# A change to a kernel

A Trainium2 kernel in Tile for eight cores. Each change is traced through the code before it is run; then its result is given, and at the end why.

## The inputs

From the reference program:

~~~python
D_MODEL = 1024
BATCH = 1
SEQ = 512
DEPTH = 2
CHUNK = 64
N_META = 16
D_FF = 2816
N_BRANCH = 3
BRANCH_W = 512
RW_HEADS = 8
RW_HEAD = 64
RW_LORA_W = 64
RW_LORA_A = 64
RW_LORA_G = 128
RW_COLS = 3 * BRANCH_W + RW_LORA_W + RW_LORA_A + RW_LORA_G
RW_GN_EPS = 64e-5
ML_HEADS = 4
ML_HEAD = 128
ML_CONV = 4
ML_CHUNK = 64
ML_COLS = 4 * BRANCH_W + 2 * ML_HEADS
DSA_HEADS = 8
DSA_HEAD = 64
DSA_LATENT = 128
IDX_HEADS = 8
IDX_HEAD = 64
TOPK_MAX = 256
QBLOCK = 128
DSA_COLS = BRANCH_W + DSA_LATENT + IDX_HEADS * IDX_HEAD + IDX_HEAD + IDX_HEADS
GATE_COLS = N_BRANCH * D_MODEL
N_IN = RW_COLS + ML_COLS + DSA_COLS + GATE_COLS
NORM_EPS = 1e-6
kernel_name = "hybrid_rwkv7_mlstm_dsa_macaron_encoder"
_drawn_inputs = setup_float32
def setup_float32(seed: int = 0) -> dict:
    key = jax.random.key(0)
    ks = iter(jax.random.split(key, 32))
    f32 = jnp.float32
    def nrm(shape, scale):
        return jax.random.normal(next(ks), shape, f32) * scale
    return {
        "x": nrm((BATCH, SEQ, D_MODEL), 1.0),
        "meta_tokens": nrm((N_META, D_MODEL), 1.0),
        "norm_gain": 1.0 + nrm((DEPTH, 6, D_MODEL), 0.02),
        "ffn_w_in": nrm((DEPTH, 2, D_MODEL, 2 * D_FF), D_MODEL ** -0.5),
        "ffn_w_out": nrm((DEPTH, 2, D_FF, D_MODEL), D_FF ** -0.5),
        "w_in": nrm((DEPTH, D_MODEL, N_IN), D_MODEL ** -0.5),
        "rw_mu": jax.random.uniform(next(ks), (DEPTH, RW_COLS), f32),
        "rw_w0": jnp.linspace(-6.5, -1.5, BRANCH_W, dtype=f32) + nrm((DEPTH, BRANCH_W), 0.1),
        "rw_w_up": nrm((DEPTH, RW_LORA_W, BRANCH_W), RW_LORA_W ** -0.5),
        "rw_a0": nrm((DEPTH, BRANCH_W), 0.1),
        "rw_a_up": nrm((DEPTH, RW_LORA_A, BRANCH_W), RW_LORA_A ** -0.5),
        "rw_g_up": nrm((DEPTH, RW_LORA_G, BRANCH_W), RW_LORA_G ** -0.5),
        "rw_k_k": 0.85 + nrm((DEPTH, BRANCH_W), 0.02),
        "rw_k_a": 1.0 + nrm((DEPTH, BRANCH_W), 0.02),
        "rw_r_k": nrm((DEPTH, RW_HEADS, RW_HEAD), 0.1),
        "rw_gn_gain": 1.0 + nrm((DEPTH, BRANCH_W), 0.02),
        "rw_gn_bias": nrm((DEPTH, BRANCH_W), 0.02),
        "ml_conv_w": nrm((DEPTH, ML_CONV, 2 * BRANCH_W), ML_CONV ** -0.5),
        "ml_conv_b": nrm((DEPTH, 2 * BRANCH_W), 0.02),
        "ml_i_bias": nrm((DEPTH, ML_HEADS), 0.1),
        "ml_f_bias": jnp.linspace(3.0, 6.0, ML_HEADS, dtype=f32) + nrm((DEPTH, ML_HEADS), 0.1),
        "ml_norm_gain": 1.0 + nrm((DEPTH, BRANCH_W), 0.02),
        "dsa_kv_norm": 1.0 + nrm((DEPTH, DSA_LATENT), 0.02),
        "dsa_w_uk": nrm((DEPTH, DSA_HEADS, DSA_HEAD, DSA_LATENT), DSA_HEAD ** -0.5),
        "dsa_w_uv": nrm((DEPTH, DSA_HEADS, DSA_LATENT, DSA_HEAD), DSA_LATENT ** -0.5),
        "w_branch": nrm((DEPTH, N_BRANCH, BRANCH_W, D_MODEL), BRANCH_W ** -0.5),
        "w_out": nrm((DEPTH, D_MODEL, D_MODEL), D_MODEL ** -0.5),
    }
def setup_float32(seed=0):
    import zlib
    import numpy as np
    out = dict(_drawn_inputs(seed))
    spreads = {}
    factors = {'rw_k_k': 3.073,
     'rw_gn_gain': 2.938,
     'ml_conv_b': 2.812,
     'ml_i_bias': 64.0,
     'ml_norm_gain': 2.836,
     'dsa_kv_norm': 3.766}
    for name, (base, spread) in spreads.items():
        noise = np.random.default_rng([zlib.crc32(name.encode()), seed]).standard_normal(out[name].shape)
        drawn = base * np.exp(spread * noise) if base else spread * noise
        out[name] = __import__('jax').numpy.asarray(drawn.astype(out[name].dtype))
    for name, factor in factors.items():
        out[name] = (out[name] * factor).astype(out[name].dtype)
    return out
def setup_inputs():
    return {k: jnp.asarray(v).astype(jnp.bfloat16) for k, v in setup_float32(0).items()}
~~~

## The kernel

This version passes the check below. Parts that the changes do not touch are left out, as marked.

~~~python
import contextlib
import math
import ml_dtypes
import numpy as np
import concourse.bass as bass
from concourse import mybir
F32 = mybir.dt.float32
BF16 = mybir.dt.bfloat16
F16 = mybir.dt.float16
AF = mybir.ActivationFunctionType
OP = mybir.AluOpType
AX = mybir.AxisListType.X
ALL8 = ("core_a", "core_b", "hbm")
GROUPS = [list(range(8))]
L = 2
D = 1024
T = 528
NM = 16
FF = 352
RWC = 1792
MLC = 2056
DSC = 1224
# ... lines 23 to 25 left out
C = 88
NEG = -1.0e30
# ... lines 28 to 66 left out
    for hf in range(2):
# ... lines 68 to 75 left out
def kernel(tc, ins, outs):
    nc = tc.nc
    V, S, G, PE = nc.vector, nc.scalar, nc.gpsimd, nc.tensor
# ... lines 79 to 93 left out
    def pool(name, bufs, **kw):
        p = tc.tile_pool(name=name, bufs=bufs, **kw)
        pools.append(p)
        return p.__enter__()
# ... lines 98 to 101 left out
    sp = pool("sp", 3)
    ps = pool("ps", 1, space=bass.MemoryType.PSUM)
    def W(name="W"):
        return ps.tile([128, 1024], F32, tag="P", name=name, bufs=2)
    def bank(tag, name, shape=(128, 512), dt=F32):
        return ps.tile(list(shape), dt, tag=tag, name=name, bufs=2)
    def A(name="A"):
        return bank("R", name)
    def Dk(name="D"):
        return bank("D", name)
    def mm(o, l, r, st=True, sp_=True):
        return PE.matmul(o, l, r, start=st, stop=sp_, skip_group_check=True)
    phase = {"pre": None, "last": [], "name": None}
    def table(name):
        if phase["name"] == name:
            return
        phase["name"] = name
        with contextlib.ExitStack() as st:
            for x in phase["last"]:
                st.enter_context(tc.issue_after(x))
            phase["pre"] = tc.keep_in_program_order(S.preload_act_table_set(name)).ins
        phase["last"] = []
    def act(*a, **k):
        with tc.issue_after(phase["pre"]):
            r = S.activation(*a, **k)
        phase["last"].append(r.ins)
        return r
    def bc(a, shape, axis):
        return a.unsqueeze(axis).broadcast_to(shape)
    hrow = ap.tile([128, D], BF16, tag="fD", name="hrow")
    cb = cp.tile([128, carr.shape[1]], BF16, name="cb")
    nc.scalar.dma_start(out=hrow[0:64, :], in_=ins["x"][0, :, :])
    nc.scalar.dma_start(out=hrow[64:66, :], in_=ins["meta_tokens"][:, :])
    nc.scalar.dma_start(out=cb[:], in_=cdram[:])
    def cn(n):
        o, w = coff[n]
        return cb[:, o:o + w]
    ident, ones, bd = cn("ident"), cn("ones"), cn("bd")
    idf = cp.tile([128, 128], F32, name="idf")
    id16 = cp.tile([128, 128], F16, name="id16")
    V.tensor_copy(id16[:], ident)
    onerow = cp.tile([128, 128], F32, name="onerow")
    V.memset(onerow[:], 1.0)
    reset = cp.tile([128, 264], BF16, name="reset")
    kbias = cp.tile([128, 264], BF16, name="kbias")
    def load_consts():
        nc.sync.dma_start(out=idf[:], in_=idd[:])
        for hf in range(2):
            nc.sync.dma_start(out=kbias[64 * hf:64 * hf + 64, :],
                              in_=kbd[bass.ds(pid, 1), hf, :].broadcast_to([64, 264]))
    NR = 72
    vcs = [cp.tile([128, NR], F32, name=f"vc{l}") for l in range(L)]
    vc1s = [cp.tile([128, NR], F32, name=f"vc1{l}") for l in range(L)]
    vchs = [cp.tile([128, NR], F32, name=f"vch{l}") for l in range(L)]
    def fin_vectors(l, vr, o, n):
        vps = ps.tile([128, 128], BF16, tag="R", name="vps", bufs=2)
        PE.transpose(vps[:, 0:n], vr[0:n, :], ident[0:n, 0:n])
        c = slice(o, o + n)
        V.tensor_copy(vcs[l][:, c], vps[:, 0:n])
        G.tensor_scalar(vc1s[l][:, c], vcs[l][:, c], -1.0, 1.0, OP.mult, OP.add)
        G.tensor_scalar(vchs[l][:, c], vcs[l][:, c], 0.5, None, OP.mult)
    def load_gains(l, q):
        vr = ap.tile([48, 128], BF16, tag="mlw0", name=f"vg{l}")
        q.dma_start(out=vr[:], in_=ins["norm_gain"][l].rearrange("i (k p) -> (i k) p", p=128))
        return vr
    def load_vectors(l):
        vr = ap.tile([24, 128], BF16, tag="mlw1", name=f"vr{l}")
# ... lines 169 to 193 left out
    def hold(tile, U):
        if U is not None:
            G.tensor_copy(tile, U[0:1, U[:].shape[1] - 1, 0, 0, 0:1])
    def load_wi(l, j, U=None):
        wi = wp.tile([128, 8, 2 * FF], BF16, name="wi")
        src = ins["ffn_w_in"][l, j].rearrange("(k p) c -> p k c", p=128)
        hold(wi[0:1, 0, 0:1], U)
        hold(wi[0:1, 0, FF:FF + 1], U)
        nc.sync.dma_start(out=wi[:, :, 0:FF], in_=src[:, :, bass.ds(pid * FF, FF)])
        nc.sync.dma_start(out=wi[:, :, FF:], in_=src[:, :, bass.ds(pid * FF + 8 * FF, FF)])
        return wi
    def load_wo(l, j, U=None):
        wo = wp.tile([128, 3, D], BF16, name="wo")
        so = ins["ffn_w_out"][l, j]
        hold(wo[0:1, 0, 0:1], U)
        hold(wo[0:1, 2, 0:1], U)
        nc.sync.dma_start(out=wo[:, 0:2, :], in_=so[0:256, :].rearrange("(k p) c -> p k c", p=128))
        nc.sync.dma_start(out=wo[0:96, 2, :], in_=so[256:352, :])
        return wo
    def load_mix(l, w, U):
        src = ins["w_in"][l].rearrange("(k p) c -> p k c", p=128)
        rw = w1.tile([128, 8, 512], BF16, name="w_rw")
# ... lines 216 to 225 left out
        ds = w1.tile([128, 8, 256], BF16, name="w_ds")
# ... lines 227 to 231 left out
        dq = w1.tile([128, 8, 1032], BF16, name="w_dq")
# ... lines 233 to 237 left out
        ml = w1.tile([128, 8, 448], BF16, name="w_ml")
# ... lines 239 to 245 left out
    def load_mix2(l, w, U):
        dma = nc.sync.dma_start
        src = ins["w_in"][l].rearrange("(k p) c -> p k c", p=128)
        gt = w1.tile([128, 8, 384], BF16, name="w_gt")
# ... lines 250 to 253 left out
        up = w1.tile([128, 320], BF16, name="w_up")
# ... lines 255 to 261 left out
    def load_mix3(l, w, U):
        dma = nc.sync.dma_start
        uk = w1.tile([128, 4, 128], BF16, name="w_uk")
# ... lines 265 to 267 left out
        uv = w1.tile([128, 8, 64], BF16, name="w_uv")
        dma(out=uv[:], in_=ins["dsa_w_uv"][l].rearrange("h c d -> c h d"))
        w["uv"] = uv
        br = w1.tile([128, 20, 128], BF16, name="w_br")
# ... lines 272 to 278 left out
        ow = w1.tile([128, D], BF16, name="w_ow")
        dma(out=ow[:], in_=ins["w_out"][l])
        w["ow"] = ow
    h = cp.tile([128, 8, 66], F32, name="h")
    def rsqrt_act(dst, src, scale, eps, shape=None):
        act(dst, src, AF.Ln, bias=eps_ap(eps), scale=scale)
        act(dst, dst, AF.Exp, scale=-0.5)
    eps_tiles = {}
    def eps_ap(v):
        if v not in eps_tiles:
            t = cp.tile([128, 1], F32, name=f"eps{len(eps_tiles)}")
            V.memset(t[:], v)
            eps_tiles[v] = t
        return eps_tiles[v][:]
    def colsum66(halves):
        sq = ap.tile([128, 8, 66], BF16, tag="sq0", name="sq")
        ss = A("ss")
        for a in range(2):
            S.activation(sq[:, 4 * a:4 * a + 4, :], halves[a], AF.Square)
            for m in range(4 * a, 4 * a + 4):
                mm(ss[:, 0:66], ones, sq[:, m, :], m == 0, m == 7)
        return ss
    def hh_(a):
        return h[:, 4 * a:4 * a + 4, :]
    def prenorm(l, gi, pair):
        ss = colsum66([hh_(0), hh_(1)])
        rstd = ap.tile([128, 66], F32, name="rstd")
        rsqrt_act(rstd[:], ss[:, 0:66], 1.0 / D, 1e-6)
        table("silu_and_others")
        hg = ap.tile([128, 8, 66], F32, tag="fC", name="hg")
        V.tensor_tensor(hg[:], h[:], bc(vcs[l][:, 8 * gi:8 * gi + 8], [128, 8, 66], 2), OP.mult)
        n = 2 if pair else 1
        uo = sp.tile([128, n, 8, 66], F16, tag="uo", name="uo", bufs=1)
        U = sp.tile([128, 2 * n, 8, 4, 66], F16, tag="U", name="U", bufs=1)
# ... lines 313 to 332 left out
        return uo, U
    def proj(o, U, wf, M, n=None):
        n = n or U[:].shape[1] // 2
        for d, a, b in ((slice(512, 1024), 0, 64), (slice(496, 512), 64, 66)):
            for v in range(n):
                for k in range(8):
                    mm(o[0:M, d], wf(k), U[:, 2 * v + k // 4, :, k % 4, a:b], v == 0 and k == 0, v == n - 1 and k == 7)
        return o[0:M, 496:1024]
    def out_proj(lhs, rhs, ks, scale, full=False):
# ... lines 342 to 344 left out
        NP = 4
        rcv = sp.tile([128, NP, 8, 2, 66], dt, tag="U", name="rcv", bufs=1)
        nslot = 2 if full else NP
        src = sp.tile([128, nslot, 8, 2, 66], dt, tag="src", name="src", bufs=1)
# ... lines 349 to 372 left out
        if full:
            fs = ap.tile([128, 8, 66], F32, tag="fD", name="fs")
# ... lines 375 to 385 left out
    def postnorm(f, gcol):
        ss = colsum66(f)
        rstd = ap.tile([128, 66], F32, name="rstd")
        rsqrt_act(rstd[:], ss[:, 0:66], 1.0 / D, 1e-6)
        t = ap.tile([128, 8, 66], F32, tag="fB", name="nt")
        for a in range(2):
            V.tensor_tensor(t[:, 4 * a:4 * a + 4, :], f[a], bc(gcol[:, 4 * a:4 * a + 4], [128, 4, 66], 2), OP.mult)
        for a in range(2):
            c = slice(4 * a, 4 * a + 4)
            V.tensor_tensor(t[:, c, :], t[:, c, :], bc(rstd[:], [128, 4, 66], 1), OP.mult)
            V.tensor_tensor(h[:, c, :], h[:, c, :], t[:, c, :], OP.add)
    def ffn(l, j, wi, wo, U, post, mid=None):
        pair = U[:].shape[1] == 4
        hT = sp.tile([128, 3, T], F16, tag="hT", name="hT", bufs=1)
        hL = ap.tile([128, 3, T], F16, tag="Praw", name="hL") if pair else None
        offs = [(0, 128), (128, 128), (256, 96)]
        for i, (o0, M) in enumerate(offs):
            gp = proj(W("gp"), U, lambda k: wi[:, k, o0:o0 + M], M)
            sg = ap.tile([128, T], F32, tag=["fA", "fB"][i % 2], name="sg")
# ... lines 405 to 417 left out
    def mixer(l, w, uo, U, hp):
        nv = U[:].shape[1] // 2
        vc, vc1, vch = vcs[l], vc1s[l], vchs[l]
        def col(i, lo=0, hi=128):
            return vc[lo:hi, i:i + 1]
        Praw = ap.tile([128, 4, T + 1], F16, name="Praw")
        V.memset(Praw[:, :, 0:1], 0.0)
        grow = ap.tile([128, T], F32, name="grow")
        rowb = ap.tile([128, T], F32, name="rowb")
        rwt = w["rw"]
        for i in range(4):
            M = 97 if i == 2 else 128
# ... lines 430 to 438 left out
        sh = ap.tile([128, 2, 4, 128], F16, name="sh")
# ... lines 440 to 442 left out
        def shifted(i, c0, K=128, M=64):
            o = A("shf")
            for hf in range(2):
                for a in range(2):
                    mm(o[64 * hf:64 * hf + 64, 0:264], sh[0:K, a, i, c0:c0 + 64],
                       Praw[0:K, i, 1 - a + 264 * hf:1 - a + 264 * hf + 264], a == 0, a == 1)
            return o[:, 0:264]
        HL = [128, 264]
        def ht(name, dt=F32, tag=None):
            return ap.tile(HL, dt, name=name, tag=tag or name)
# ... lines 453 to 465 left out
        sgl = ap.tile([128, 2, 264], F16, name="sgl")
        for hf in range(2):
# ... lines 468 to 474 left out
        for hf in range(2):
# ... lines 476 to 513 left out
        kt = ht("kt")
# ... lines 515 to 517 left out
        bb = ht("bb")
# ... lines 519 to 523 left out
        kp = ht("kp")
        V.tensor_tensor(kp[:], kn[:], wi_[:], OP.mult)
        rt = ht("rt")
# ... lines 527 to 540 left out
        def cs(c):
            return slice(64 * (c // 3), 64 * (c // 3) + 64), slice((c % 3) * C, (c % 3) * C + C)
        prio_rw = tc.cur_priority
        dst_, dq = w["ds"], w["dq"]
        nat = proj(W("kip"), U, lambda k: dst_[:, k, 128:256], 128)
        kix = ap.tile([128, 2, T], F16, name="kix")
# ... lines 547 to 558 left out
        qT = [ap.tile([128, 4, 66], F16, name="qT0")]
        S.activation(qT[0][:], qps[0][:, :, 0:66], AF.Copy)
        if hp:
            qT.append(ap.tile([128, 4, 66], F16, name="qT1"))
            V.tensor_tensor(qT[1][:], qps[0][:, :, 0:66], qT[0][:], OP.subtract)
        QS = ap.tile([128, 4, 2, 64], F16, name="QS")
# ... lines 565 to 569 left out
        for hf in range(2):
# ... lines 571 to 574 left out
        wab = ap.tile([128, 8], F32, name="wab")
        S.activation(wab[:], wi_ps[:, 0:8], AF.Abs)
        wsg = ap.tile([128, 8], F32, name="wsg")
        S.activation(wsg[:], wi_ps[:, 0:8], AF.Sign)
        acc = kbias[:]
        for hh in range(8):
# ... lines 581 to 585 left out
            rl = sp.tile(HL, F32, name="rl", bufs=2)
            S.activation(rl[:], o[:, 0:264], AF.Relu, scale=wab[:, hh:hh + 1])
            sc = ap.tile(HL, F32, name="sc") if hh == 0 else sc
            V.scalar_tensor_tensor(sc[:], rl[:], wsg[:, hh:hh + 1], acc, OP.mult, OP.add)
            acc = sc[:]
        top = ap.tile([128, 128], F32, name="top")
        wk = ap.tile(HL, F32, name="wk")
# ... lines 593 to 598 left out
        topb = ap.tile([64, 128], F32, name="topb")
        V.tensor_copy(topb[:], top[64:128, :])
        V.tensor_tensor(top[0:64, :], topb[:, ::-1], top[0:64, :], OP.max)
        thr = ap.tile([128, 1], F32, name="thr")
        V.tensor_reduce(thr[0:64, :], top[0:64, :], AX, OP.min)
        V.tensor_copy(thr[64:128, :], thr[0:64, :])
        mneg = ap.tile(HL, BF16, name="mneg")
# ... lines 606 to 609 left out
        conv = ap.tile([128, 8, 128], F16, name="conv")
        for j in range(8):
            G.tensor_scalar(conv[:, j, :], ident, vc[:, 59 + j:60 + j], None, OP.mult)
        qk = []
        for i in range(2):
            raw = ap.tile([128, T + 3], F16, name=f"qkraw{i}")
# ... lines 616 to 626 left out
            z = ap.tile([128, T], F16, name=f"qk{i}")
            act(z[:], o[:, 0:528], AF.Silu, bias=col(67 + i))
            qk.append(z)
        nat = proj(W("vp"), U, lambda k: mlt[:, k, 256:384], 128)
        vT = ap.tile([128, T], F16, tag="qkraw0", name="vT")
        S.activation(vT[:], nat, AF.Copy)
        nat = proj(W("op"), U, lambda k: mlt[:, k, 384:448], 64)
        og = ap.tile([64, T], F16, name="og")
        act(og[:], nat, AF.Tanh, scale=0.5)
        V.tensor_scalar(og[:], og[:], 0.5, 0.5, OP.mult, OP.add)
        gt = w["gt"]
        tg = sp.tile([128, 3, T], F16, tag="hT", name="tg", bufs=1)
        for g in range(3):
            nat = proj(W("gtp"), U, lambda k: gt[:, k, 128 * g:128 * g + 128], 128, 1)
            act(tg[:, g, :], nat, AF.Tanh, scale=0.5)
        table("natural_log_exp_and_others")
        with tc.high_priority(offset=tc.cur_priority - prio_rw):
            def gram(a, b, masks):
                res = [ap.tile([C, 6, C], F16, tag=n[2] if len(n) > 2 else "g_" + n[0], name="g_" + n[0]) for n in masks]
                for hf in range(2):
                    v = A("gr").rearrange("p (c t) -> p c t", t=128)
                    for c in range(3 * hf, 3 * hf + 3):
                        pr, fr = cs(c)
                        mm(v[0:C, c % 3, 0:C], a[pr, fr], b[pr, fr])
                    for n, o in zip(masks, res):
                        V.tensor_tensor(o[:, 3 * hf:3 * hf + 3, :], v[0:C, 0:3, 0:C],
                                        bc(cn(n[1])[0:C, :], [C, 3, C], 1), OP.mult)
                return res
            (nT,) = gram(bb, kt, [("nT", "up22")])
            n_, l44, l88 = gram(kt, bb, [("n", "lo22"), ("l44", "lo44"), ("l88", "lo88")])
            id6 = bc(ident[0:C, 0:C], [C, 6, C], 1)
            X = ap.tile([C, 6, C], F16, name="X0")
            V.tensor_tensor(X[:], nT[:], id6, OP.add)
            a_, b2 = nT, n_
            def mm6(dst, l, r, extra=None, eng=0):
                for hf in range(2):
                    v = A("w6").rearrange("p (c t) -> p c t", t=128)
                    for c in range(3 * hf, 3 * hf + 3):
                        mm(v[0:C, c % 3, 0:C], l[:, c, :], r[:, c, :], True, extra is None)
                        if extra is not None:
                            mm(v[0:C, c % 3, 0:C], ident[0:C, 0:C], extra[:, c, :], False, True)
                    if (hf + eng) % 2 == 0:
                        V.tensor_copy(dst[:, 3 * hf:3 * hf + 3, :], v[0:C, 0:3, 0:C])
                    else:
                        S.activation(dst[:, 3 * hf:3 * hf + 3, :], v[0:C, 0:3, 0:C], AF.Copy)
            for i in range(4):
                na = ap.tile([C, 6, C], F16, name=f"pa{i % 2}")
                nb = ap.tile([C, 6, C], F16, name=f"pb{i % 2}")
# ... lines 675 to 679 left out
                X = ap.tile([C, 6, C], F16, name=f"X{1 + i % 2}")
                mm6(X, b2, Xo, Xo)
            XT = ap.tile([C, 6, C], F16, tag="pb1", name="XT")
# ... lines 683 to 687 left out
            for i, lo in enumerate([l44, l88]):
                Z = ap.tile([C, 6, C], F16, tag="pb0", name="Z")
                mm6(Z, lo, X)
                Xn = ap.tile([C, 6, C], F16, tag=["X0", "pa0"][i], name=f"Xm{i}")
                mm6(Xn, XT, Z, X)
                if i == 0:
                    XTn = ap.tile([C, 6, C], F16, tag="pa1", name="XTm")
                    mm6(XTn, Z, XT, XT, eng=1)
                    XT = XTn
                X = Xn
            (akk,) = gram(kp, kt, [("akk", "strict", "g_nT")])
            (ark,) = gram(kp, rt, [("ark", "incl", "g_n")])
            (arb,) = gram(bb, rt, [("arb", "incl")])
            tks = []
            rhs = ap.tile([C, 6, 128], F16, name="rhspq")
            for i, src in enumerate([v_sb, kt16, kpe, nbe]):
                o = rhs if i == 1 else ap.tile([C, 6, 64], F16, name=f"tok{i}")
# ... lines 705 to 716 left out
            PQ = ap.tile([C, 6, 128], F16, name="PQ")
# ... lines 718 to 726 left out
            PT = ap.tile([128, 3, C], F16, name="PT")
            S.activation(PT[:], pt_ps[:, 0:3, 0:C], AF.Copy)
            dwc = ap.tile([128, 3, 64], F32, name="dwc")
# ... lines 730 to 735 left out
            MT = ap.tile([128, 3, 64], F16, name="MT")
# ... lines 737 to 742 left out
            NN = ap.tile([128, 3, 64], F32, name="NN")
            S.activation(NN[0:64, 1:3, :], n_ps[0:64, 1:3, :], AF.Copy)
            S.activation(NN[64:128, :, :], n_ps[64:128, 0:3, :], AF.Copy)
            SS = ap.tile([128, 6, 64], F16, name="SS")
# ... lines 747 to 758 left out
            nU = ap.tile([C, 6, 64], F16, name="nU")
# ... lines 760 to 785 left out
            pay = ap.tile([128, 2, 264], F16, name="pay")
            V.tensor_tensor(pay[:, 0, :], yc[:], gate[:], OP.mult)
        nat = proj(W("ckvp"), U, lambda k: dst_[:, k, 0:128], 128)
        csq = ap.tile([128, T], BF16, tag="sq0", name="csq")
        S.activation(csq[:], nat, AF.Square)
        craw = ap.tile([128, T], F32, tag="fD", name="craw")
        V.tensor_scalar(craw[:], nat, col(70), None, OP.mult)
        cs_ps = W("csps")
        mm(cs_ps[:, 0:512], ones, csq[:, 0:512])
        mm(cs_ps[:, 512:528], ones, csq[:, 512:528])
        crs = ap.tile([128, T], F32, tag="fE", name="crs")
        rsqrt_act(crs[:], cs_ps[:, 0:T], 1.0 / 128, 1e-6)
        ckT = ap.tile([128, T], F16, name="ckT")
        ckl = None
        if hp:
            V.tensor_tensor(craw[:], craw[:], crs[:], OP.mult)
            S.activation(ckT[:], craw[:], AF.Copy)
            ckl = ap.tile([128, T], F16, name="ckl")
            V.tensor_tensor(ckl[:], craw[:], ckT[:], OP.subtract)
        else:
            V.tensor_tensor(ckT[:], craw[:], crs[:], OP.mult)
        ck_ps = bank("D", "ckps", (128, 8, 128), F16)
        for b in range(6):
            PE.transpose(ck_ps[0:C, b, :], ckT[:, C * b:C * b + C], id16[:])
        ckt = ap.tile([C, 6, 128], F16, name="ckt")
        S.activation(ckt[:], ck_ps[0:C, 0:6], AF.Copy)
        uk = w["uk"]
        qlx = ap.tile([128, 8, 64], F16, name="qlx")
        qll = ap.tile([128, 8, 64], F16, name="qll") if hp else None
        qlm = ap.tile([128, 8, 2], F16, name="qlm")
        for a in range(2):
            ql_ps = Dk("qlps").rearrange("p (h t) -> p h t", t=128)
            po = slice(64 * a, 64 * a + 64)
            for i in range(4):
                for v, q_ in enumerate(qT):
                    mm(ql_ps[:, i, 0:66], uk[po, i, :], q_[po, i, :], v == 0, v == len(qT) - 1)
            c = slice(4 * a, 4 * a + 4)
            S.activation(qlx[:, c, :], ql_ps[:, :, 0:64], AF.Copy, scale=0.125)
            if hp:
                V.scalar_tensor_tensor(qll[:, c, :], ql_ps[:, :, 0:64], 0.125, qlx[:, c, :], OP.mult, OP.subtract)
            S.activation(qlm[:, c, :], ql_ps[:, :, 64:66], AF.Copy, scale=0.125)
        mx = ap.tile([128, 8], F32, name="mx")
# ... lines 828 to 834 left out
        mxb = ap.tile([64, 8], F32, name="mxb")
        V.tensor_copy(mxb[:], mx[64:128, :])
        V.tensor_tensor(mxb[:], mxb[:], mx[0:64, :], OP.max)
        dmx = ap.tile([128, 8, 64], BF16, name="dmx")
# ... lines 839 to 843 left out
        nm = ap.tile([16, 2], F32, name="nm")
        V.tensor_reduce(nm[:, 0:1], lm[0:16, 0:16], AX, OP.max, negate=True)
        pm = ap.tile([16, 16], F32, name="pm")
        act(pm[:], lm[0:16, 0:16], AF.Exp, bias=nm[:, 0:1], accum_out=nm[:, 1:2])
        V.reciprocal(nm[:, 1:2], nm[:, 1:2])
        pmb = ap.tile([16, 16], F16, name="pmb")
# ... lines 850 to 852 left out
        pms = ap.tile([16, 16], F16, name="pms")
        V.tensor_copy(pms[:], pmt[0:16, :])
        pT = sp.tile([C, 6, 512], F16, tag="src", name="pT", bufs=1)
# ... lines 856 to 866 left out
        olt = ap.tile([128, 8, 66], F16, name="olt")
# ... lines 868 to 873 left out
        rdn = ap.tile([128, 512], F32, tag="fD", name="rdn")
# ... lines 875 to 886 left out
        payd = ap.tile([128, 4, 66], F16, name="payd")
        S.activation(payd[:], yd[:, :, 0:66], AF.Copy)
        fg, ig = grow[64:65, :], grow[96:97, :]
        ra, rF = grow[0:1, :], grow[32:33, :]
        rg, rM = rowb[0:1, :], rowb[32:33, :]
        S.activation(ra, fg, AF.Abs)
        act(ra, ra, AF.Exp, scale=-1.0)
        act(ra, ra, AF.Ln, bias=eps_ap(1.0)[0:1])
        V.scalar_tensor_tensor(ra, fg, 0.0, ra, OP.min, OP.subtract)
        V.tensor_tensor_scan(rF, onerow[0:1, 0:1].broadcast_to([1, T]), ra, 0.0, OP.mult, OP.add)
        V.tensor_tensor(rg, ig, rF, OP.subtract)
        V.tensor_tensor_scan(rM, rg, rg, 0.0, OP.max, OP.max)
        V.tensor_tensor(rF, rF, rM, OP.add)
        act(rF, rF, AF.Exp, scale=-1.0)
        gc_ps = W("gcps")
        for b in range(5):
            n = 128 if b < 4 else 16
            mm(gc_ps[0:n, b:b + 1], rowb[0:1, 128 * b:128 * b + n], onerow[0:1, 0:1])
        gcol = ap.tile([128, 5], F32, name="gcol")
        lsc = -0.5 * math.log(128.0)
        V.tensor_scalar(gcol[:, 0:4], gc_ps[:, 0:4], lsc, None, OP.add)
        V.tensor_scalar(gcol[0:16, 4:5], gc_ps[0:16, 4:5], lsc, None, OP.add)
        mb = W("mb")
        for a0, a1 in ((0, 512), (512, 528)):
            mm(mb[:, a0:a1], onerow[32:33, 0:128], rowb[32:33, a0:a1])
        mbs = ap.tile([128, T], F32, tag="fA", name="mbs")
        V.tensor_copy(mbs[:], mb[:, 0:T])
        em_ps = W("emps")
        for a0, a1 in ((0, 512), (512, 528)):
            mm(em_ps[:, a0:a1], onerow[32:33, 0:128], grow[32:33, a0:a1])
        ems = ap.tile([128, T], F32, tag="fB", name="ems")
        S.activation(ems[:], em_ps[:, 0:T], AF.Copy)
        vt_ps = bank("P", "vtps", (128, 16, 128), F16)
        for b in range(5):
            n = 128 if b < 4 else 16
            PE.transpose(vt_ps[0:n, b, :], vT[:, 128 * b:128 * b + n], id16[:])
        vtok = ap.tile([128, 5, 128], F16, name="vtok")
        V.tensor_copy(vtok[:, 0:4, :], vt_ps[:, 0:4, :])
        V.memset(vtok[:, 4, :], 0.0)
        V.tensor_copy(vtok[0:16, 4, :], vt_ps[0:16, 4, :])
        wts = []
        for b in range(5):
            n = 128 if b < 4 else 16
            j0 = 128 * b
            s_ps = W("sps")
            if j0 < 512:
                mm(s_ps[0:n, j0:512], qk[1][:, j0:j0 + n], qk[0][:, j0:512])
            mm(s_ps[0:n, 512:528], qk[1][:, j0:j0 + n], qk[0][:, 512:528])
            e = sp.tile([128, T], F16, name="mle", bufs=2)
            act(e[0:n, j0:], mbs[0:n, j0:], AF.Exp, scale=-1.0, bias=gcol[0:n, b:b + 1])
            wt_ = ap.tile([128, T - j0], F16, name=f"mlw{b}")
            if b == 4:
                V.memset(wt_[:], 0.0)
            V.scalar_tensor_tensor(wt_[0:n, :], e[0:n, j0:], 128.0 ** -0.5, s_ps[0:n, j0:528], OP.min, OP.mult)
            G.tensor_tensor(wt_[0:n, 0:n], wt_[0:n, 0:n], cn("caus")[0:n, 0:n], OP.mult)
            wts.append(wt_)
        num = W("num")
        den = W("den")
        for dst, lf in ((num, lambda b, n: vtok[0:n, b, :]), (den, lambda b, n: ones[0:n, :])):
            for b in range(4):
                j0 = 128 * b
                mm(dst[:, j0:512], lf(b, 128), wts[b][:, 0:512 - j0], b == 0, b == 3)
            for b in range(5):
                n = 128
                j0 = 128 * b
                mm(dst[:, 512:528], lf(b, n), wts[b][0:n, 512 - j0:528 - j0], b == 0, b == 4)
        dab = ap.tile([128, T], F32, tag="fC", name="dab")
        S.activation(dab[:], den[:, 0:T], AF.Abs)
        V.tensor_tensor(dab[:], dab[:], ems[:], OP.max)
        S.activation(dab[:], dab[:], AF.Square, scale=1e-3)
        nsq = ap.tile([128, T], BF16, tag="sq1", name="nsq")
        S.activation(nsq[:], num[:, 0:T], AF.Square)
        nq_ps = W("nqps")
        mm(nq_ps[:, 0:512], ones, nsq[:, 0:512])
        mm(nq_ps[:, 512:528], ones, nsq[:, 512:528])
        V.scalar_tensor_tensor(dab[:], nq_ps[:, 0:T], 1.0 / 128, dab[:], OP.mult, OP.add)
        act(dab[0:64, :], dab[0:64, :], AF.Ln)
        act(dab[0:64, :], dab[0:64, :], AF.Exp, scale=-0.5)
        V.scalar_tensor_tensor(og[:], og[:], col(69, 0, 64), dab[0:64, :], OP.mult, OP.mult)
        for hf in range(2):
            V.tensor_tensor(pay[64 * hf:64 * hf + 64, 1, :], num[0:64, 264 * hf:264 * hf + 264],
                            og[:, 264 * hf:264 * hf + 264], OP.mult)
        Y = sp.tile([128, 8, 2, 264], F16, tag="U", name="Y", bufs=1)
        YD = ap.tile([128, 8, 4, 66], F16, tag="Praw", name="YD")
# ... lines 971 to 982 left out
        for g in range(2):
# ... lines 984 to 988 left out
            a = ap.tile([128, 2, 264], F32, tag=["fA", "fB"][g], name=f"mixa{g}")
# ... lines 990 to 999 left out
        a2 = ap.tile([128, T], F32, tag="fE", name="mixa2")
        mx_b = ap.tile([128, 2, T], F16, name="mixb")
# ... lines 1002 to 1017 left out
    for q in range(2):
        hp = ps.tile([128, 4, 128], BF16, tag="R", name="hp", bufs=2)
# ... lines 1020 to 1024 left out
    uo, U = prenorm(0, 0, True)
# ... lines 1026 to 1032 left out
    ffn(0, 0, wi, wo, U, 1, mid=lambda: fin_vectors(0, vr, 48, 24))
    uo, U = prenorm(0, 2, True)
# ... lines 1035 to 1039 left out
    uo, U = prenorm(0, 4, False)
    wm = {}
    load_mix(1, wm, U)
    def mid1():
        fin_vectors(1, vg1, 0, 48)
        fin_vectors(1, vr1, 48, 24)
    ffn(0, 1, wi, wo, U, 5, mid=mid1)
    wi = load_wi(1, 0)
    uo, U = prenorm(1, 0, False)
# ... lines 1049 to 1052 left out
    uo, U = prenorm(1, 2, False)
    wi, wo = load_wi(1, 1, U), load_wo(1, 1, U)
    mixer(1, wm, uo, U, False)
    uo, U = prenorm(1, 4, False)
# ... lines 1057 to 1060 left out
    ob = ap.tile([128, 512], BF16, tag="fE", name="ob")
    for hf in range(2):
        S.activation(ob[64 * hf:64 * hf + 64, :], op[0:64, 4 * hf:4 * hf + 4, :].rearrange("p k t -> p (k t)"), AF.Copy)
    OB = sp.tile([128, 8, 512], BF16, tag="src", name="OB", bufs=1)
# ... lines 1065 to 1067 left out
    for hf in range(2):
# ... lines 1069 to 1073 left out
~~~

## The check

Each version is built for the chip and then run in the instruction-level simulator with its race detector on. The run must end, and the outputs must be finite and agree with the reference within bounds. A version can fail by a data race, a semaphore race, a deadlock, NaN or inf, wrong values, a read of memory that it has not written, or a refusal by the build. The simulator fills memory that was never written with NaN and refuses most reads of bytes that still belong to an earlier tile. Tile gives a tile its slot at its first write; tiles of one tag take their slots in the order in which the code first writes them, while other ready work may be reordered; a deadlock over slots is found when the kernel is built.

## Change 1, to the kernel above

~~~diff
--- before.py
+++ after.py
@@ -588,6 +588,45 @@
             sc = ap.tile(HL, F32, name="sc") if hh == 0 else sc
             V.scalar_tensor_tensor(sc[:], rl[:], wsg[:, hh:hh + 1], acc, OP.mult, OP.add)
             acc = sc[:]
+        nat = proj(W("ckvp"), U, lambda k: dst_[:, k, 0:128], 128)
+        csq = ap.tile([128, T], BF16, tag="sq0", name="csq")
+        S.activation(csq[:], nat, AF.Square)
+        craw = ap.tile([128, T], F32, tag="fD", name="craw")
+        S.activation(craw[:], nat, AF.Copy, scale=col(70))
+        cs_ps = W("csps")
+        mm(cs_ps[:, 0:512], ones, csq[:, 0:512])
+        mm(cs_ps[:, 512:528], ones, csq[:, 512:528])
+        crs = ap.tile([128, T], F32, tag="fE", name="crs")
+        rsqrt_act(crs[:], cs_ps[:, 0:T], 1.0 / 128, 1e-6)
+        ckT = ap.tile([128, T], F16, name="ckT")
+        ckl = None
+        if hp:
+            V.tensor_tensor(craw[:], craw[:], crs[:], OP.mult)
+            S.activation(ckT[:], craw[:], AF.Copy)
+            ckl = ap.tile([128, T], F16, name="ckl")
+            V.tensor_tensor(ckl[:], craw[:], ckT[:], OP.subtract)
+        else:
+            V.tensor_tensor(ckT[:], craw[:], crs[:], OP.mult)
+        ck_ps = bank("D", "ckps", (128, 8, 128), F16)
+        for b in range(6):
+            PE.transpose(ck_ps[0:C, b, :], ckT[:, C * b:C * b + C], id16[:])
+        ckt = ap.tile([C, 6, 128], F16, name="ckt")
+        S.activation(ckt[:], ck_ps[0:C, 0:6], AF.Copy)
+        uk = w["uk"]
+        qlx = ap.tile([128, 8, 64], F16, name="qlx")
+        qll = ap.tile([128, 8, 64], F16, name="qll") if hp else None
+        qlm = ap.tile([128, 8, 2], F16, name="qlm")
+        for a in range(2):
+            ql_ps = Dk("qlps").rearrange("p (h t) -> p h t", t=128)
+            po = slice(64 * a, 64 * a + 64)
+            for i in range(4):
+                for v, q_ in enumerate(qT):
+                    mm(ql_ps[:, i, 0:66], uk[po, i, :], q_[po, i, :], v == 0, v == len(qT) - 1)
+            c = slice(4 * a, 4 * a + 4)
+            S.activation(qlx[:, c, :], ql_ps[:, :, 0:64], AF.Copy, scale=0.125)
+            if hp:
+                V.scalar_tensor_tensor(qll[:, c, :], ql_ps[:, :, 0:64], 0.125, qlx[:, c, :], OP.mult, OP.subtract)
+            S.activation(qlm[:, c, :], ql_ps[:, :, 64:66], AF.Copy, scale=0.125)
         top = ap.tile([128, 128], F32, name="top")
         wk = ap.tile(HL, F32, name="wk")
         cur = acc
@@ -641,19 +680,29 @@
             act(tg[:, g, :], nat, AF.Tanh, scale=0.5)
         table("natural_log_exp_and_others")
         with tc.high_priority(offset=tc.cur_priority - prio_rw):
-            def gram(a, b, masks):
-                res = [ap.tile([C, 6, C], F16, tag=n[2] if len(n) > 2 else "g_" + n[0], name="g_" + n[0]) for n in masks]
+            def gram(a, b, first, rest):
+                res = []
+                if first:
+                    o1 = ap.tile([C, 6, C], F16, name="g_" + first[0])
+                    res.append(o1)
+                cpy = ap.tile([C, 6, C], F16, tag="mixb", name="g_copy") if rest else None
                 for hf in range(2):
                     v = A("gr").rearrange("p (c t) -> p c t", t=128)
+                    hs = slice(3 * hf, 3 * hf + 3)
                     for c in range(3 * hf, 3 * hf + 3):
                         pr, fr = cs(c)
                         mm(v[0:C, c % 3, 0:C], a[pr, fr], b[pr, fr])
-                    for n, o in zip(masks, res):
-                        V.tensor_tensor(o[:, 3 * hf:3 * hf + 3, :], v[0:C, 0:3, 0:C],
-                                        bc(cn(n[1])[0:C, :], [C, 3, C], 1), OP.mult)
+                    if first:
+                        V.tensor_tensor(o1[:, hs, :], v[0:C, 0:3, 0:C], bc(cn(first[1])[0:C, :], [C, 3, C], 1), OP.mult)
+                    if rest:
+                        S.activation(cpy[:, hs, :], v[0:C, 0:3, 0:C], AF.Copy)
+                for n in rest:
+                    o = ap.tile([C, 6, C], F16, tag=n[2] if len(n) > 2 else "g_" + n[0], name="g_" + n[0])
+                    G.tensor_tensor(o[:], cpy[:], bc(cn(n[1])[0:C, :], [C, 6, C], 1), OP.mult)
+                    res.append(o)
                 return res
-            (nT,) = gram(bb, kt, [("nT", "up22")])
-            n_, l44, l88 = gram(kt, bb, [("n", "lo22"), ("l44", "lo44"), ("l88", "lo88")])
+            (nT,) = gram(bb, kt, ("nT", "up22"), [])
+            n_, l44, l88 = gram(kt, bb, ("n", "lo22"), [("l44", "lo44"), ("l88", "lo88")])
             id6 = bc(ident[0:C, 0:C], [C, 6, C], 1)
             X = ap.tile([C, 6, C], F16, name="X0")
             V.tensor_tensor(X[:], nT[:], id6, OP.add)
@@ -679,6 +728,12 @@
                 Xo = X
                 X = ap.tile([C, 6, C], F16, name=f"X{1 + i % 2}")
                 mm6(X, b2, Xo, Xo)
+                if i == 0:
+                    (akk,) = gram(kp, kt, None, [("akk", "strict", "g_nT")])
+                elif i == 1:
+                    (ark,) = gram(kp, rt, None, [("ark", "incl", "g_n")])
+                elif i == 2:
+                    (arb,) = gram(bb, rt, None, [("arb", "incl")])
             XT = ap.tile([C, 6, C], F16, tag="pb1", name="XT")
             for hf in range(2):
                 xtp = bank("R", "xtp", (128, 4, 128), F16)
@@ -695,9 +750,6 @@
                     mm6(XTn, Z, XT, XT, eng=1)
                     XT = XTn
                 X = Xn
-            (akk,) = gram(kp, kt, [("akk", "strict", "g_nT")])
-            (ark,) = gram(kp, rt, [("ark", "incl", "g_n")])
-            (arb,) = gram(bb, rt, [("arb", "incl")])
             tks = []
             rhs = ap.tile([C, 6, 128], F16, name="rhspq")
             for i, src in enumerate([v_sb, kt16, kpe, nbe]):
@@ -785,45 +837,86 @@
             V.tensor_tensor(yc[:], yc[:], bon[:], OP.add)
             pay = ap.tile([128, 2, 264], F16, name="pay")
             V.tensor_tensor(pay[:, 0, :], yc[:], gate[:], OP.mult)
-        nat = proj(W("ckvp"), U, lambda k: dst_[:, k, 0:128], 128)
-        csq = ap.tile([128, T], BF16, tag="sq0", name="csq")
-        S.activation(csq[:], nat, AF.Square)
-        craw = ap.tile([128, T], F32, tag="fD", name="craw")
-        V.tensor_scalar(craw[:], nat, col(70), None, OP.mult)
-        cs_ps = W("csps")
-        mm(cs_ps[:, 0:512], ones, csq[:, 0:512])
-        mm(cs_ps[:, 512:528], ones, csq[:, 512:528])
-        crs = ap.tile([128, T], F32, tag="fE", name="crs")
-        rsqrt_act(crs[:], cs_ps[:, 0:T], 1.0 / 128, 1e-6)
-        ckT = ap.tile([128, T], F16, name="ckT")
-        ckl = None
-        if hp:
-            V.tensor_tensor(craw[:], craw[:], crs[:], OP.mult)
-            S.activation(ckT[:], craw[:], AF.Copy)
-            ckl = ap.tile([128, T], F16, name="ckl")
-            V.tensor_tensor(ckl[:], craw[:], ckT[:], OP.subtract)
-        else:
-            V.tensor_tensor(ckT[:], craw[:], crs[:], OP.mult)
-        ck_ps = bank("D", "ckps", (128, 8, 128), F16)
-        for b in range(6):
-            PE.transpose(ck_ps[0:C, b, :], ckT[:, C * b:C * b + C], id16[:])
-        ckt = ap.tile([C, 6, 128], F16, name="ckt")
-        S.activation(ckt[:], ck_ps[0:C, 0:6], AF.Copy)
-        uk = w["uk"]
-        qlx = ap.tile([128, 8, 64], F16, name="qlx")
-        qll = ap.tile([128, 8, 64], F16, name="qll") if hp else None
-        qlm = ap.tile([128, 8, 2], F16, name="qlm")
-        for a in range(2):
-            ql_ps = Dk("qlps").rearrange("p (h t) -> p h t", t=128)
-            po = slice(64 * a, 64 * a + 64)
-            for i in range(4):
-                for v, q_ in enumerate(qT):
-                    mm(ql_ps[:, i, 0:66], uk[po, i, :], q_[po, i, :], v == 0, v == len(qT) - 1)
-            c = slice(4 * a, 4 * a + 4)
-            S.activation(qlx[:, c, :], ql_ps[:, :, 0:64], AF.Copy, scale=0.125)
-            if hp:
-                V.scalar_tensor_tensor(qll[:, c, :], ql_ps[:, :, 0:64], 0.125, qlx[:, c, :], OP.mult, OP.subtract)
-            S.activation(qlm[:, c, :], ql_ps[:, :, 64:66], AF.Copy, scale=0.125)
+        fg, ig = grow[64:65, :], grow[96:97, :]
+        ra, rF = grow[0:1, :], grow[32:33, :]
+        rg, rM = rowb[0:1, :], rowb[32:33, :]
+        S.activation(ra, fg, AF.Abs)
+        act(ra, ra, AF.Exp, scale=-1.0)
+        act(ra, ra, AF.Ln, bias=eps_ap(1.0)[0:1])
+        V.scalar_tensor_tensor(ra, fg, 0.0, ra, OP.min, OP.subtract)
+        V.tensor_tensor_scan(rF, onerow[0:1, 0:1].broadcast_to([1, T]), ra, 0.0, OP.mult, OP.add)
+        V.tensor_tensor(rg, ig, rF, OP.subtract)
+        V.tensor_tensor_scan(rM, rg, rg, 0.0, OP.max, OP.max)
+        V.tensor_tensor(rF, rF, rM, OP.add)
+        act(rF, rF, AF.Exp, scale=-1.0)
+        gc_ps = W("gcps")
+        for b in range(5):
+            n = 128 if b < 4 else 16
+            mm(gc_ps[0:n, b:b + 1], rowb[0:1, 128 * b:128 * b + n], onerow[0:1, 0:1])
+        gcol = ap.tile([128, 5], F32, name="gcol")
+        lsc = -0.5 * math.log(128.0)
+        V.tensor_scalar(gcol[:, 0:4], gc_ps[:, 0:4], lsc, None, OP.add)
+        V.tensor_scalar(gcol[0:16, 4:5], gc_ps[0:16, 4:5], lsc, None, OP.add)
+        mb = W("mb")
+        for a0, a1 in ((0, 512), (512, 528)):
+            mm(mb[:, a0:a1], onerow[32:33, 0:128], rowb[32:33, a0:a1])
+        mbs = ap.tile([128, T], F32, tag="fA", name="mbs")
+        S.activation(mbs[:], mb[:, 0:T], AF.Copy)
+        em_ps = W("emps")
+        for a0, a1 in ((0, 512), (512, 528)):
+            mm(em_ps[:, a0:a1], onerow[32:33, 0:128], grow[32:33, a0:a1])
+        ems = ap.tile([128, T], F32, tag="fB", name="ems")
+        S.activation(ems[:], em_ps[:, 0:T], AF.Copy)
+        vt_ps = bank("P", "vtps", (128, 16, 128), F16)
+        for b in range(5):
+            n = 128 if b < 4 else 16
+            PE.transpose(vt_ps[0:n, b, :], vT[:, 128 * b:128 * b + n], id16[:])
+        vtok = ap.tile([128, 5, 128], F16, name="vtok")
+        V.tensor_copy(vtok[:, 0:4, :], vt_ps[:, 0:4, :])
+        V.memset(vtok[:, 4, :], 0.0)
+        V.tensor_copy(vtok[0:16, 4, :], vt_ps[0:16, 4, :])
+        wts = []
+        for b in range(5):
+            n = 128 if b < 4 else 16
+            j0 = 128 * b
+            s_ps = W("sps")
+            if j0 < 512:
+                mm(s_ps[0:n, j0:512], qk[1][:, j0:j0 + n], qk[0][:, j0:512])
+            mm(s_ps[0:n, 512:528], qk[1][:, j0:j0 + n], qk[0][:, 512:528])
+            e = sp.tile([128, T], F16, name="mle", bufs=2)
+            act(e[0:n, j0:], mbs[0:n, j0:], AF.Exp, scale=-1.0, bias=gcol[0:n, b:b + 1])
+            wt_ = ap.tile([128, T - j0], F16, name=f"mlw{b}")
+            if b == 4:
+                V.memset(wt_[:], 0.0)
+            V.scalar_tensor_tensor(wt_[0:n, :], e[0:n, j0:], 128.0 ** -0.5, s_ps[0:n, j0:528], OP.min, OP.mult)
+            G.tensor_tensor(wt_[0:n, 0:n], wt_[0:n, 0:n], cn("caus")[0:n, 0:n], OP.mult)
+            wts.append(wt_)
+        num = W("num")
+        den = W("den")
+        for dst, lf in ((num, lambda b, n: vtok[0:n, b, :]), (den, lambda b, n: ones[0:n, :])):
+            for b in range(4):
+                j0 = 128 * b
+                mm(dst[:, j0:512], lf(b, 128), wts[b][:, 0:512 - j0], b == 0, b == 3)
+            for b in range(5):
+                n = 128
+                j0 = 128 * b
+                mm(dst[:, 512:528], lf(b, n), wts[b][0:n, 512 - j0:528 - j0], b == 0, b == 4)
+        dab = ap.tile([128, T], F32, tag="fC", name="dab")
+        S.activation(dab[:], den[:, 0:T], AF.Abs)
+        V.tensor_tensor(dab[:], dab[:], ems[:], OP.max)
+        S.activation(dab[:], dab[:], AF.Square, scale=1e-3)
+        nsq = ap.tile([128, T], BF16, tag="sq1", name="nsq")
+        S.activation(nsq[:], num[:, 0:T], AF.Square)
+        nq_ps = W("nqps")
+        mm(nq_ps[:, 0:512], ones, nsq[:, 0:512])
+        mm(nq_ps[:, 512:528], ones, nsq[:, 512:528])
+        V.scalar_tensor_tensor(dab[:], nq_ps[:, 0:T], 1.0 / 128, dab[:], OP.mult, OP.add)
+        act(dab[0:64, :], dab[0:64, :], AF.Ln)
+        act(dab[0:64, :], dab[0:64, :], AF.Exp, scale=-0.5)
+        V.scalar_tensor_tensor(og[:], og[:], col(69, 0, 64), dab[0:64, :], OP.mult, OP.mult)
+        for hf in range(2):
+            V.tensor_tensor(pay[64 * hf:64 * hf + 64, 1, :], num[0:64, 264 * hf:264 * hf + 264],
+                            og[:, 264 * hf:264 * hf + 264], OP.mult)
         mx = ap.tile([128, 8], F32, name="mx")
         for hh in range(8):
             o = Dk("lgps")
@@ -886,86 +979,6 @@
             mm(yd[po, hh // 2, 0:66], uv[:, hh, :], olt[:, 4 * (hh % 2) + hh // 2, :])
         payd = ap.tile([128, 4, 66], F16, name="payd")
         S.activation(payd[:], yd[:, :, 0:66], AF.Copy)
-        fg, ig = grow[64:65, :], grow[96:97, :]
-        ra, rF = grow[0:1, :], grow[32:33, :]
-        rg, rM = rowb[0:1, :], rowb[32:33, :]
-        S.activation(ra, fg, AF.Abs)
-        act(ra, ra, AF.Exp, scale=-1.0)
-        act(ra, ra, AF.Ln, bias=eps_ap(1.0)[0:1])
-        V.scalar_tensor_tensor(ra, fg, 0.0, ra, OP.min, OP.subtract)
-        V.tensor_tensor_scan(rF, onerow[0:1, 0:1].broadcast_to([1, T]), ra, 0.0, OP.mult, OP.add)
-        V.tensor_tensor(rg, ig, rF, OP.subtract)
-        V.tensor_tensor_scan(rM, rg, rg, 0.0, OP.max, OP.max)
-        V.tensor_tensor(rF, rF, rM, OP.add)
-        act(rF, rF, AF.Exp, scale=-1.0)
-        gc_ps = W("gcps")
-        for b in range(5):
-            n = 128 if b < 4 else 16
-            mm(gc_ps[0:n, b:b + 1], rowb[0:1, 128 * b:128 * b + n], onerow[0:1, 0:1])
-        gcol = ap.tile([128, 5], F32, name="gcol")
-        lsc = -0.5 * math.log(128.0)
-        V.tensor_scalar(gcol[:, 0:4], gc_ps[:, 0:4], lsc, None, OP.add)
-        V.tensor_scalar(gcol[0:16, 4:5], gc_ps[0:16, 4:5], lsc, None, OP.add)
-        mb = W("mb")
-        for a0, a1 in ((0, 512), (512, 528)):
-            mm(mb[:, a0:a1], onerow[32:33, 0:128], rowb[32:33, a0:a1])
-        mbs = ap.tile([128, T], F32, tag="fA", name="mbs")
-        V.tensor_copy(mbs[:], mb[:, 0:T])
-        em_ps = W("emps")
-        for a0, a1 in ((0, 512), (512, 528)):
-            mm(em_ps[:, a0:a1], onerow[32:33, 0:128], grow[32:33, a0:a1])
-        ems = ap.tile([128, T], F32, tag="fB", name="ems")
-        S.activation(ems[:], em_ps[:, 0:T], AF.Copy)
-        vt_ps = bank("P", "vtps", (128, 16, 128), F16)
-        for b in range(5):
-            n = 128 if b < 4 else 16
-            PE.transpose(vt_ps[0:n, b, :], vT[:, 128 * b:128 * b + n], id16[:])
-        vtok = ap.tile([128, 5, 128], F16, name="vtok")
-        V.tensor_copy(vtok[:, 0:4, :], vt_ps[:, 0:4, :])
-        V.memset(vtok[:, 4, :], 0.0)
-        V.tensor_copy(vtok[0:16, 4, :], vt_ps[0:16, 4, :])
-        wts = []
-        for b in range(5):
-            n = 128 if b < 4 else 16
-            j0 = 128 * b
-            s_ps = W("sps")
-            if j0 < 512:
-                mm(s_ps[0:n, j0:512], qk[1][:, j0:j0 + n], qk[0][:, j0:512])
-            mm(s_ps[0:n, 512:528], qk[1][:, j0:j0 + n], qk[0][:, 512:528])
-            e = sp.tile([128, T], F16, name="mle", bufs=2)
-            act(e[0:n, j0:], mbs[0:n, j0:], AF.Exp, scale=-1.0, bias=gcol[0:n, b:b + 1])
-            wt_ = ap.tile([128, T - j0], F16, name=f"mlw{b}")
-            if b == 4:
-                V.memset(wt_[:], 0.0)
-            V.scalar_tensor_tensor(wt_[0:n, :], e[0:n, j0:], 128.0 ** -0.5, s_ps[0:n, j0:528], OP.min, OP.mult)
-            G.tensor_tensor(wt_[0:n, 0:n], wt_[0:n, 0:n], cn("caus")[0:n, 0:n], OP.mult)
-            wts.append(wt_)
-        num = W("num")
-        den = W("den")
-        for dst, lf in ((num, lambda b, n: vtok[0:n, b, :]), (den, lambda b, n: ones[0:n, :])):
-            for b in range(4):
-                j0 = 128 * b
-                mm(dst[:, j0:512], lf(b, 128), wts[b][:, 0:512 - j0], b == 0, b == 3)
-            for b in range(5):
-                n = 128
-                j0 = 128 * b
-                mm(dst[:, 512:528], lf(b, n), wts[b][0:n, 512 - j0:528 - j0], b == 0, b == 4)
-        dab = ap.tile([128, T], F32, tag="fC", name="dab")
-        S.activation(dab[:], den[:, 0:T], AF.Abs)
-        V.tensor_tensor(dab[:], dab[:], ems[:], OP.max)
-        S.activation(dab[:], dab[:], AF.Square, scale=1e-3)
-        nsq = ap.tile([128, T], BF16, tag="sq1", name="nsq")
-        S.activation(nsq[:], num[:, 0:T], AF.Square)
-        nq_ps = W("nqps")
-        mm(nq_ps[:, 0:512], ones, nsq[:, 0:512])
-        mm(nq_ps[:, 512:528], ones, nsq[:, 512:528])
-        V.scalar_tensor_tensor(dab[:], nq_ps[:, 0:T], 1.0 / 128, dab[:], OP.mult, OP.add)
-        act(dab[0:64, :], dab[0:64, :], AF.Ln)
-        act(dab[0:64, :], dab[0:64, :], AF.Exp, scale=-0.5)
-        V.scalar_tensor_tensor(og[:], og[:], col(69, 0, 64), dab[0:64, :], OP.mult, OP.mult)
-        for hf in range(2):
-            V.tensor_tensor(pay[64 * hf:64 * hf + 64, 1, :], num[0:64, 264 * hf:264 * hf + 264],
-                            og[:, 264 * hf:264 * hf + 264], OP.mult)
         Y = sp.tile([128, 8, 2, 264], F16, tag="U", name="Y", bufs=1)
         YD = ap.tile([128, 8, 4, 66], F16, tag="Praw", name="YD")
         with tc.collective(replica_groups=GROUPS, shared_outs=[Y[:]], sems=1) as cc:
~~~

### Trace

1. Hunks in order.
 - Hunk 1 puts the latent-KV block (`ckvp`, `csq`, `craw`, `crs`, `ckT`, `ckt`, `qlx`, `qlm`) before the top-k. `craw` moves from Vector to `S.activation(craw[:], nat, AF.Copy, scale=col(70))`. SBUF tags sq0, fD, fE; PSUM tags P and D.
 - Hunk 2 rewrites `gram`: one optional mask straight from PSUM, the others through an F16 `cpy` (tag mixb) and a GpSimd multiply.
 - Hunk 3 calls the `akk`, `ark`, `arb` grams in loop trips 0, 1, 2.
 - Hunk 4 removes their old calls.
 - Hunk 5 removes the old latent block and puts the mLSTM block before the DSA logits. `mbs` moves from Vector to ScalarE.
 - Hunk 6 removes the old mLSTM block.

2. Hunk 1, operands. `col(70)` is `vc[0:128, 70:71]`, a [128,1] F32 column from `fin_vectors` (columns 48 to 71), a legal per-partition ScalarE scale. `nat` is PSUM, which ScalarE may read; output is F32 SBUF. `dst_` and `qT` are set above the new place. `qT[1]` exists only under `hp`, as the loop over `qT` expects. Every name has its writer before its first read.

3. Does Ln run with the wrong activation table? The Trainium skill (ScalarE: Activation LUTs) says a missing function does not fault but writes wrong results, and that a back-end pass puts a load before each activation needing one. The set of that phase holds both, so the move costs no extra loads. A wrong result is not shown.

4. Slots of fD and fE in hunk 1. `craw` and `crs` end at the `ckT` multiply (or `ckl`). The next printed users are `rdn` (fD) and `mixa2` (fE), both after them in code order. `hrow` and earlier tenants are older. The mixer's left-out lines might name these tags; no printed line shows a live tenant across the new place.

5. PSUM in hunk 1. `ckvp` then `csps` take the two P slots. `ckvp` is read by `csq` and `craw`, both free of later waits, so its slot returns. `ckps` and two `qlps` take D in turn: the third needs `ckps` or the first `qlps` released, and `ckps` is released by the `ckt` copy, which depends only on the transposes. No cycle.

6. Hunk 2, sizes and shapes. `cpy` is [88,6,88] F16: 6*88*2 = 1056 bytes per partition. The tag's other tile `mx_b` is 2*528*2 = 2112 bytes, so the slot does not grow. With hf=0 chunks 0..2 are written, with hf=1 chunks 3..5; the GpSimd multiply reads all six after both copies. GpSimd operands `cpy`, the `cb` mask and `o` are all in SBUF; the PSUM prohibition is respected.

7. Do the reused g_nT and g_n slots wait on themselves? Trip 0 writes `akk` into g_nT after `mm6(X, b2, Xo, Xo)`. The X0 sum has read nT; lines 675 to 679, left out, hold the trip's squaring. The pa/pb tiles and later `b2` use point to nT and n being replaced after trip 0. `ark` takes g_n on trip 1. `arb` has its own tag on trip 2. Trip 3 calls none. The next `cpy` waits for the preceding GpSimd reads, which need only written masks and a free output. No printed line reads nT or n after trip 0, so nothing printed closes a loop.

8. Are values the same through F16? Formerly, the F32 PSUM value was multiplied by the mask, then rounded to F16, so the discarded triangle became zero while still F32. Now `S.activation(cpy..., AF.Copy)` rounds the unmasked gram to F16 first. Kept entries round to the same number if the mask is 0 or ±1. Discarded entries need to stay below F16's 65504, else inf times 0 gives NaN.

9. How large is the discarded triangle? `kp = kn * wi_` is the key times an inverse cumulative decay, held in F32 (`ht` default), and `rt` carries the forward one. For s>t the factor is exp(W_t - W_s), growing up to 87 steps in a chunk of C=88; the chunk's reference point cancels. The decay lines are left out; the usual RWKV-7 form is 0.6065*sigmoid(w0 + lora) per step. On the last head w0 runs from about -2.1 to -1.5 with 0.1 noise, and the lora adds a spread near 0.57.

10. Numbers for the last head. Mean sigmoid near w0=-1.5 is about 0.195; over 87 steps 0.6065*0.195*87 = 10.3. The w0 noise moves that by about 0.8 and step noise by 0.5, so the top of 64 channels over six chunks reaches about 11.5 to 12: e^11.5 is about 99000. Key size is near 0.4, receptance near 0.8, so one product has spread about 0.35, and a corner entry of `gram(kp, rt, ...)` has scale about 35000. Dozens of near-corner entries per chunk, six chunks and two layers make some entry above 65504 likely.

11. The other copies. `gram(kt, bb)` uses a normalised key on both sides, about 1/8 each, so corners are in the low thousands. `akk` mixes 0.4 with 1/8: several thousand. `arb` is similar. Only `ark` approaches the limit. On it an infinite element reaches `G.tensor_tensor(o[:], cpy[:], mask, OP.mult)` where "incl" is zero, and inf times 0 is NaN.

12. Hunk 5. `grow`, `rowb`, `qk`, `vT`, `og` are all written before the rw block's end, and `pay` is allocated just above. `mbs` through `S.activation(..., AF.Copy)` reads PSUM legally. fA, fB and fC have their next printed uses at `mixa0` and `mixa1`, after `ems` and `mbs` end.

13. P slots in hunk 5: `num` and `den` hold both; `den` is released by the Abs copy, then `nqps` takes its slot while `num` waits for `og`. `og` needs only `dab`, which needs `nqps`. The chain ends without a cycle. `wts[4]` is zeroed over all 128 rows by its memset, and `vtok[:,4,:]` likewise, so the 128-row tail matmuls read written bytes. The later DSA block takes `src` and fD after these, with no new crossing.

14. Weighing. Races and slots close on printed lines. The table order costs no extra loads. The one fault traced is the unmasked F16 copy of the r·k gram: it depends on the drawn decays, but the estimate puts corner entries above 65504 more likely than not, and inf times the mask's 0 is NaN. The forecast is NaN, with real room for a pass if the decays are milder.

Verdict before the run: it produces NaN or inf (chance of passing: 40 in 100).

### Result

The version produced NaN or inf.

~~~text
concourse.bass_interp.WorkerFailure: Worker process crashed during simulation: 8 (exit code 1)
Worker 8 raised bass_rust.NonfiniteError: g_copy_1724 has 17 nonfinite elements, 0.03658746556473829%
~~~

## Trying a fix

Steps 8 to 10 found this fault: `g_copy_1724` is a `cpy` tile, and 17 of its 88*6*88 = 46464 elements are the printed 0.0366 percent. A repair can carry the unmasked gram in F32 until the mask; the shared `cpy` allocation covers all four such grams.

~~~diff
--- before.py
+++ after.py
@@ -686,5 +686,5 @@
                     o1 = ap.tile([C, 6, C], F16, name="g_" + first[0])
                     res.append(o1)
-                cpy = ap.tile([C, 6, C], F16, tag="mixb", name="g_copy") if rest else None
+                cpy = ap.tile([C, 6, C], F32, tag="mixb", name="g_copy") if rest else None
                 for hf in range(2):
                     v = A("gr").rearrange("p (c t) -> p c t", t=128)
~~~

The copy out of PSUM now keeps F32, so a large discarded entry stays finite, the zero of the mask clears it, and F16 rounding comes after, as before the change. The tile takes 6*88*4 = 2112 bytes, exactly what `mx_b` takes in tag mixb, so space does not grow. GpSimd reads F32 with a BF16 mask. The remaining risk is a fault in the later moved blocks that the stop hid, such as the moved Ln. Chance of passing: 86 in 100.

The patched version passed the check.

The run confirms that widening `cpy` removes the nonfinite values and that no other fault stops the check; it does not show which gram overflowed, and the patched version was not run on a chip. Of the moved Ln, the one in the latent block of hunk 1 comes before the grams in the code; those in the mLSTM block of hunk 5 come after them. The patch cures the fault: the mask is applied in F32 again. It adds no wait in the code and gives up only the F16 width of the copy. The shared line leaves no other printed gram copy to mend.

## Why change 1 failed

The deciding rule is arithmetic on the code's dtypes: mask first, round to F16 after. Before the change, `V.tensor_tensor` read F32 PSUM and multiplied by the mask, so a discarded entry never met F16's 65504. A chip whose F16 rounding also gives infinity would be harmed too (not run): infinity times a zero mask entry is NaN, and the tiles made from that copy carry it onward.

The trace in hindsight. The forecast was right, by the true cause. Step 8 decided it; steps 9 and 10 supplied the size. Their products recount: 0.6065*0.195*87 = 10.3, and e^11.5 is about 99000. Step 6's 1056 and 2112 bytes are right.

Step 12 is false in a detail: "fA, fB and fC have their next printed uses at `mixa0` and `mixa1`". Those tiles use only fA and fB; after `dab`, fC's next printed user is `hg`. Its claim that `rowb` is written before the rw block's end is not shown either: no printed line writes `rowb` there, and the rows read, 0 and 32, are written as `rg` and `rM` inside hunk 5, before their reads.

Steps 9 to 11 guess the left-out decay and key lines, so "Only `ark` approaches the limit" stays unproved; `kp`·`rt` is likely. Steps 4 and 7 rest partly on left-out lines. The pass of the patched version settles that the F16 width was the fault, and that step 3's Ln and the moved blocks do not fail the check.

To carry over. When a masked multiply from F32 PSUM is split into a copy and a later mask, check the copy's dtype against the largest entry that the mask used to discard, since masking after an F16 overflow cannot remove it.
